# A change to a kernel

A Trainium2 kernel in raw Bass. Each change is traced through the code before it is run; then its result is given, and at the end why.

## The inputs

From the reference program:

~~~python
D_MODEL = 1024
BATCH = 1
SEQ = 1024
DEPTH = 1
DEC_BATCH = 8
DEC_SEQ = 1
PAST_LEN = 1024
PAGE_SIZE = 128
CHUNK = 128
A_GROUPS = 8
A_GROUP_DIM = 64
A_WIDTH = A_GROUPS * A_GROUP_DIM
HEAD_DIM = 64
HEADS_PER_GROUP = 4
DILATION_GROUPS = ((128, 1), (512, 4), (2048, 16))
N_DGROUPS = len(DILATION_GROUPS)
B_QK_WIDTH = N_DGROUPS * HEADS_PER_GROUP * HEAD_DIM
B_OUT_WIDTH = HEADS_PER_GROUP * HEAD_DIM
ROPE_THETA = 10000.0
IN_SPLITS = (A_WIDTH, 2 * A_WIDTH, 2 * A_WIDTH + B_QK_WIDTH, 2 * A_WIDTH + 2 * B_QK_WIDTH,
             2 * A_WIDTH + 3 * B_QK_WIDTH, 2 * A_WIDTH + 3 * B_QK_WIDTH + D_MODEL)
IN_WIDTH = 2 * A_WIDTH + 3 * B_QK_WIDTH + 2 * D_MODEL
N_EXPERT_GROUPS = 4
EXPERTS_PER_GROUP = 8
N_EXPERTS = N_EXPERT_GROUPS * EXPERTS_PER_GROUP
TOP_K = 2
D_EXPERT = 512
MOE_BLOCK = 128
EPS = 1e-6
kernel_name = 'gated_gmlp_dilated_swa_hiermoe_step'
~~~

The reference program's inputs, by name, type and shape:

~~~text
x_prompt: float32 [1, 1024, 1024]
x_sample: float32 [8, 1, 1024]
cache_kv_g0: float32 [1, 8, 128, 2, 4, 64]
cache_kv_g1: float32 [1, 8, 512, 2, 4, 64]
cache_kv_g2: float32 [1, 8, 1024, 2, 4, 64]
norm1_g: float32 [1, 1024]
w_in: float32 [1, 1024, 5376]
b_in: float32 [1, 5376]
a_ln_g: float32 [1, 512]
a_ln_b: float32 [1, 512]
w_spatial: float32 [1, 8, 128, 128]
b_spatial: float32 [1, 8, 128]
w_a_proj: float32 [1, 512, 1024]
w_b_proj: float32 [1, 256, 1024]
w_o: float32 [1, 1024, 1024]
norm2_g: float32 [1, 1024]
w_group_router: float32 [1, 1024, 4]
b_group_router: float32 [1, 4]
w_expert_router: float32 [1, 1024, 32]
b_expert_router: float32 [1, 32]
w_gate: float32 [1, 32, 1024, 512]
w_up: float32 [1, 32, 1024, 512]
w_down: float32 [1, 32, 512, 1024]
final_norm_g: float32 [1024]
~~~

## The kernel

This version passes the check below. Parts that the changes do not touch are left out, as marked.

~~~python
from contextlib import ExitStack, contextmanager
import numpy as np
import concourse.bass as bass
from concourse import mybir
from concourse.alu_op_type import AluOpType as ALU
ACT = mybir.ActivationFunctionType
F32 = mybir.dt.float32
F32R = mybir.dt.float32r
I32 = mybir.dt.int32
X = mybir.AxisListType.X
P = 128
D = 1024
KD = D // P
SEQ = 1024
NS = 8
TOK = SEQ + NS
NT = SEQ // P
TILES = NT + 1
PAST = 1024
AW = 512
NG = 3
DIL = (1, 4, 16)
WIN = (128, 512, 2048)
KEEP = tuple(min(w, SEQ) for w in WIN)
CACHED = (128, 128, 64)
H = 4
DH = 64
HW = H * DH
# ... lines 29 to 36 left out
NBMAX = NE + 2 * TOK // BLK
NONE = 1 << 12
assert NONE > 2 * TOK
CW = 256
AR = HW + 2 * H
COL_U, COL_VA, COL_Q, COL_K, COL_V = 0, AW, 2 * AW, 2 * AW + NG * HW, 2 * AW + 2 * NG * HW
COL_GA = 2 * AW + 3 * NG * HW
COL_GB = COL_GA + D
# ... lines 45 to 51 stand in the diff
NC1 = len(CHUNKS)
for _i in range(4):
    CHUNKS += [("ga", _i, COL_GA + _i * CW), ("gb", _i, COL_GB + _i * CW)]
NCH = len(CHUNKS)
TC = 344
NTC = TOK // TC
STEPS = []
for _c in range(NC1):
    if CHUNKS[_c][0] == "u":
        STEPS += [(_c, n, j) for n in range(2) for j in range(NTC)]
    else:
        STEPS += [(_c, t, 0) for t in range(TILES)]
NSTEP = len(STEPS)
FIRST_STEP = [min(i for i, s in enumerate(STEPS) if s[0] == c) for c in range(NC1)]
FIRST_STEP.append(NSTEP)
SPLIT_AT = [FIRST_STEP[c] + (6 if c == 0 else 1) for c in range(NC1)]
ATT = [(g, j) for g in range(NG) for j in range(NT)]
ATT_AT = [FIRST_STEP[4 * g + 3] + 1 + j for g, j in ATT]
AT_STEP = {s: a for a, s in enumerate(ATT_AT)}
def rows(t):
# ... lines 72 to 94 stand in the diff
        front = []
        def sem(name):
            front.append(nc.alloc_semaphore(name))
            return front[-1]
        def sem_b(name):
            return ctx.enter_context(nc.semaphore(name))
# ... lines 101 to 106 stand in the diff
        gl_d = scratch("first_gate_logits", (2 * 2, P, NTC, TC))
        x2_d = scratch("x_after_mix", (TOK, D))
        h2_d = scratch("moe_input", (TOK, D))
        ys_d = scratch("expert_rows", (2 * TOK, D))
        base = (nc.sbuf_base + 63) // 64 * 64
        top = nc.sbuf_usable_end
# ... lines 113 to 121 left out
        keep = Region(base)
        ident = keep("ident", [P, P])
        logits = keep("logits", [P, TILES, 36])
        gate2 = keep("gate2", [P, TILES, 2])
        blk = keep("block_table", [1, 2, NBMAX], I32)
        nblk = keep("n_blocks", [1, 2], I32)
        bcol = keep("bias_columns", [P, ZW // P])
        eps = keep("epsilon", [P, 1])
        mv = keep("va_moments", [P, TILES, 2])
        ss = keep("square_sums", [P, TILES])
        rstd = keep("rstd", [P, TILES])
        hh_at = keep.at
        r0 = Region(hh_at)
        hh = r0("h_T_hi", [P, KD, TOK], F32R)
        hl = r0("h_T_lo", [P, KD, TOK], F32R)
# ... lines 137 to 142 left out
        def bank(i):
            return psum[:, i, :]
# ... lines 145 to 154 left out
        x_rows = [a["x_prompt"][0, t * P:(t + 1) * P] for t in range(NT)] + \
                 [a["x_sample"].rearrange("b s d -> (b s) d")]
        kv_p = [out[2 + g].rearrange("l b s two h e -> (l b s) two (h e)") for g in range(NG)]
        kv_s = [out[5 + g].rearrange("l b s two h e -> (l b s) two (h e)") for g in range(NG)]
        v_chunk = out[8].rearrange("l b s c -> (l b s) c")
        r1 = Region(r1_at)
        va = r1("va", [P, TILES, AW])
        u_at = r1.at
        uT = r1("u_T", [P, 4, TOK])
        r1b_at = r1.at
# ... lines 165 to 170 stand in the diff
        probT = r1("prob_T", [P, 2 * H, P])
        rec = r1("record", [P, 4, AR])
        mask = r1("mask_band", [P, 2 * P])
        mask2 = r1("mask_residues", [P, P])
        lnst = r1("ln_stats", [P, 16])
        zr = r1("z_rows", [P, 2, HW])
        rot = r1("rotated", [P, 3, HW])
        ropet = r1("rope_term", [P, 2, HW])
# ... lines 179 to 197 left out
        s_cs = sem("cos_sin_in")
        s_wh = sem("w_hi_ready")
        s_wl = sem("w_lo_ready")
        s_pj = sem("projected")
        s_z = sem("z_rows_ready")
        s_fm = sem("feature_rows_ready")
        s_rope = sem("rotated_ready")
# ... lines 205 to 211 stand in the diff
        s_sb = sem("scores_masked")
        s_nm = sem("row_max_ready")
        s_ex = sem("prob_ready")
        s_pT = sem("prob_transposed")
        s_pTa = sem("prob_T_half0")
        s_pTb = sem("prob_T_half1")
        s_pv = sem("values_weighted")
# ... lines 219 to 222 left out
        RING = [i for i, (c, t, _) in enumerate(STEPS)
                if CHUNKS[c][0] in "qk" or (CHUNKS[c][0] == "v" and t == NT)]
        RPOS = {s: n for n, s in enumerate(RING)}
        def stores(i):
            c, t, _ = STEPS[i]
            kind, g, _ = CHUNKS[c]
            if t == NT:
                return 1 if kind == "q" else 2
# ... lines 231 to 238 stand in the diff
        ROTPOS = {s: n for n, s in enumerate(ROTATED)}
        EVICT_DVE = [i for i, s in enumerate(STEPS) if CHUNKS[s[0]][0] != "u"]
        DPOS = {s: n for n, s in enumerate(EVICT_DVE)}
        def wait_evicted(eng, i):
            if i in DPOS:
                eng.wait_ge(s_z, DPOS[i] + 1)
            else:
                eng.wait_ge(s_fm, i - len(EVICT_DVE) + 1)
        def with_prev(n):
            return sum(has_prev(*ATT[m]) for m in range(n))
        def rec_stored(n):
            return n // 4 + 1
        with nc.Block() as block:
            @block.sync
            def _(sp):
                def load_x(t):
                    if t >= 3:
                        sp.wait_ge(s_hT, t - 2)
                    sp.dma_start(xin[0:rows(t), t % 3, :], x_rows[t]).then_inc(s_x[t % 3], 16)
                def load_chunk(c):
                    kind, _, col = CHUNKS[c]
# ... lines 260 to 262 left out
                    if c < NC1 and kind != "u":
                        if c >= 2:
                            sp.wait_ge(s_z, DPOS[FIRST_STEP[c - 1] - 1] + 1)
# ... lines 266 to 269 left out
                sp.dma_start(brows[:], a["b_in"][0].rearrange("(j p) -> j p", p=P)).then_inc(s_const, 16)
                sp.dma_start(g1row[:], a["norm1_g"][0].partition_broadcast(P)).then_inc(s_const, 16)
                load_x(1)
                sp.dma_start(raw[:, 0], w_in_v[:, :, CHUNKS[0][2]:CHUNKS[0][2] + CW]).then_inc(s_w[0], 16)
                load_x(2)
                sp.dma_start(raw[:, 1], w_in_v[:, :, CHUNKS[1][2]:CHUNKS[1][2] + CW]).then_inc(s_w[1], 16)
# ... lines 276 to 281 stand in the diff
                    c, t, _ = STEPS[i]
                    kind, g, _ = CHUNKS[c]
                    if kind in "qk":
                        if stores(i):
                            sp.wait_ge(s_rope, ROTPOS[i] + 1)
                    elif t == NT:
                        sp.wait_ge(s_z, DPOS[i] + 1)
                    if i in RPOS:
                        s = RPOS[i] % 3
                        which = "qkv".index(kind)
                        if t == NT:
                            sp.dma_start(new_d[3 * g + which], rot[0:NS, s, :]).then_inc(s_ro[s], 16)
# ... lines 294 to 304 stand in the diff
                    sp.dma_start(perm_rows(att_d[g, 0:SEQ], g, j), rec[:, n % 4, :]) \
                      .then_inc(s_recd[n % 4], 16)
                for i in range(NSTEP + 3):
                    if i + 3 < TILES:
# ... lines 309 to 323 stand in the diff
                for s in range(3):
# ... lines 325 to 331 stand in the diff
                for i in ROTATED:
                    c, t, _ = STEPS[i]
# ... lines 334 to 340 stand in the diff
                    sin_hi = cs[0:r, t, DH + 32:2 * DH].unsqueeze(1).to_broadcast([r, H, 32])
                    t0 = ropet[0:r, 0, :].rearrange("p (h e) -> p h e", h=H)
                    t1 = ropet[0:r, 1, :].rearrange("p (h e) -> p h e", h=H)
                    pool.tensor_tensor(t0, z, cosb, ALU.mult).then_inc(s_pool, 1)
                    pool.tensor_tensor(t1[:, :, 0:32], z[:, :, 32:DH], sin_lo, ALU.mult).then_inc(s_pool, 1)
                    pool.tensor_tensor(t1[:, :, 32:DH], z[:, :, 0:32], sin_hi, ALU.mult).then_inc(s_pool, 1)
                    pool.wait_ge(s_pool, 3 * (n + 1))
                    if RPOS[i] >= 3:
                        old = RING[RPOS[i] - 3]
                        if old in TPOS:
                            pool.wait_ge(s_rT, TPOS[old] + 1)
                        if ring_stored(RPOS[old]):
                            pool.wait_ge(s_ro[slot], 16 * ring_stored(RPOS[old]))
                    pool.tensor_tensor(rot[0:r, slot, :], ropet[0:r, 0, :], ropet[0:r, 1, :], ALU.add) \
                        .then_inc(s_rope, 1)
                    pool.wait_ge(s_rope, n + 1)
            @block.scalar
            def _(act):
                def h_hi(t):
                    r = rows(t)
                    act.wait_ge(s_hT, t + 1)
                    for half in range(2):
                        src = bank(3 + 2 * (t % 2) + half).rearrange("p (k q) -> p k q", k=4)[:, :, 0:r]
                        nc.scalar.copy(hh[:, 4 * half:4 * half + 4, t * P:t * P + r], src).then_inc(s_hh, 1)
                def norm_root(t):
                    r = rows(t)
# ... lines 367 to 378 left out
                nc.scalar.copy(bcol[:], bank(0)[:, 0:ZW // P]).then_inc(s_bcol, 1)
                def split_hi(c):
                    act.wait_ge(s_w[c % 2], 16 * (c // 2 + 1))
                    if c >= 2:
                        act.wait_ge(s_pj, FIRST_STEP[c - 1])
# ... lines 384 to 390 left out
                for i in range(NSTEP + 3):
# ... lines 392 to 394 left out
                    if i < NSTEP and i == SPLIT_AT[STEPS[i][0]]:
                        split_hi(STEPS[i][0] + 1)
                    if i < NSTEP and CHUNKS[STEPS[i][0]][0] == "u":
                        c, n, j = STEPS[i]
                        f = 2 * CHUNKS[c][1] + n
                        act.wait_ge(s_pj, i + 1)
                        act.wait_ge(s_bcol, 1)
                        nc.scalar.activation(uT[:, f, j * TC:(j + 1) * TC], bank(i % 2)[:, 0:TC],
                                             ACT.Gelu_apprx_tanh,
                                             bias=bcol[:, COL_U // P + f:COL_U // P + f + 1]).then_inc(s_fm, 1)
                    if i >= 2 and i - 2 in TPOS:
                        n = TPOS[i - 2]
# ... lines 407 to 414 stand in the diff
                        nc.scalar.copy(probT[:, 0:H, :].rearrange("p a q -> p (a q)"), bank(5)).then_inc(s_pTa, 1)
                    if i in AT_STEP:
                        b = AT_STEP[i]
                        g, j = ATT[b]
                        k0 = 0 if has_prev(g, j) else P
                        act.wait_ge(s_nm, b + 1)
                        for h in range(H):
                            e = nc.scalar.activation(prob[:, h, k0:2 * P], prob[:, h, k0:2 * P], ACT.Exp,
                                                     bias=rec[:, b % 4, HW + h:HW + h + 1],
                                                     accum_out=rec[:, b % 4, HW + H + h:HW + H + h + 1])
                        e.then_inc(s_ex, 1)
                    if i >= 1 and i - 1 < NSTEP and CHUNKS[STEPS[i - 1][0]][0] == "va":
                        c, t, _ = STEPS[i - 1]
                        half = va[0:rows(t), t, CHUNKS[c][1] * CW:(CHUNKS[c][1] + 1) * CW]
# ... lines 429 to 431 left out
            def _(dve):
                link = chain_of(dve, s_dve)
                nc.vector.memset(eps[:], EPS).then_inc(s_eps, 1)
                nc.vector.memset(logits[:, NT, :], 0.0).then_inc(s_eps, 1)
# ... lines 436 to 442 left out
                def h_lo(t):
                    r = rows(t)
                    for half in range(2):
                        dve.wait_ge(s_hh, 2 * t + half + 1)
                        src = bank(3 + 2 * (t % 2) + half).rearrange("p (k q) -> p k q", k=4)[:, :, 0:r]
                        cols = slice(t * P, t * P + r)
                        ks = slice(4 * half, 4 * half + 4)
                        nc.vector.tensor_tensor(hl[:, ks, cols], src, hh[:, ks, cols].bitcast(F32),
                                                ALU.subtract).then_inc(s_hl, 1)
                def norm_rows(t):
                    r = rows(t)
# ... lines 454 to 464 left out
                for i in range(NSTEP + 3):
                    if i + 2 < TILES:
                        norm_rows(i + 2)
                    if i < NSTEP and i == SPLIT_AT[STEPS[i][0]]:
                        split_lo(STEPS[i][0] + 1)
                    if i in DPOS:
                        c, t, _ = STEPS[i]
                        kind, g, _ = CHUNKS[c]
                        r = rows(t)
                        dve.wait_ge(s_pj, i + 1)
                        dve.wait_ge(s_b[c % 2], 16 * (c // 2 + 1))
                        if kind in "qk":
                            if ROTPOS[i] >= 2:
                                dve.wait_ge(s_rope, ROTPOS[i] - 1)
                            dst = zr[0:r, ROTPOS[i] % 2, :]
# ... lines 480 to 495 stand in the diff
                    if i + 2 < TILES:
                        h_lo(i + 2)
                    if i >= 2 and i - 2 in AT_STEP:
                        b = AT_STEP[i - 2]
                        dve.wait_ge(s_pv, b + 1)
                        nc.vector.tensor_copy(rec[:, b % 4, 0:HW], bank(7)[:, 0:HW]).then_inc(s_rec, 1)
# ... lines 502 to 507 left out
                    if i in AT_STEP:
# ... lines 509 to 525 left out
                        nc.vector.tensor_reduce(rec[:, b % 4, HW:HW + H], prob[:, :, k0:2 * P], X, ALU.max,
                                                negate=True).then_inc(s_nm, 1)
                    if i >= 2 and i - 2 < NSTEP and CHUNKS[STEPS[i - 2][0]][:2] == ("va", 1):
                        t = STEPS[i - 2][1]
                        r = rows(t)
# ... lines 531 to 536 left out
            def _(pe):
                pe.wait_ge(s_const, 16 * 3)
                nc.tensor.transpose(bank(0)[:, 0:ZW // P], brows[:], ident[0:ZW // P, 0:ZW // P]).then_inc(s_bT, 1)
                def norm_T(t):
                    r = rows(t)
# ... lines 542 to 544 left out
                    for k in range(KD):
                        dst = bank(3 + 2 * (t % 2) + k // 4)[:, (k % 4) * P:(k % 4) * P + r]
                        m = nc.tensor.transpose(dst, xin[0:r, t % 3, k * P:(k + 1) * P], ident[0:r, 0:r])
# ... lines 548 to 550 left out
                def project(i):
                    c, t, j = STEPS[i]
                    kind, g, _ = CHUNKS[c]
# ... lines 554 to 557 left out
                    if i == FIRST_STEP[c]:
# ... lines 559 to 561 left out
                    for k in range(KD):
                        H_, L_ = wh[:, c % 2, k], wl[:, c % 2, k]
                        if kind == "u":
                            dst = bank(i % 2)[:, 0:TC]
                            xs = (hh[:, k, j * TC:(j + 1) * TC], hl[:, k, j * TC:(j + 1) * TC])
                            H_, L_ = H_[:, t * P:(t + 1) * P], L_[:, t * P:(t + 1) * P]
# ... lines 568 to 575 stand in the diff
                                                 stop=(k == KD - 1 and n == 2))
                    m.then_inc(s_pj, 1)
                for i in range(NSTEP + 3):
                    if i < NSTEP:
                        project(i)
                    if i + 2 < TILES:
                        norm_T(i + 2)
                    if i >= 2 and i - 2 in TPOS:
                        n = TPOS[i - 2]
                        pe.wait_ge(s_rope, ROTPOS[i - 2] + 1)
                        if n:
                            pe.wait_ge(s_qk, n)
                        for pair in range(2):
                            m = nc.tensor.transpose(bank(2)[:, pair * P:(pair + 1) * P],
                                                    rot[:, RPOS[i - 2] % 3, pair * P:(pair + 1) * P], ident[:])
                        m.then_inc(s_rT, 1)
                    if i >= 2 and i - 2 in AT_STEP:
# ... lines 593 to 598 stand in the diff
                            pe.wait_ge(s_rec, b)
                        for h in range(H):
                            vcols = slice(h * DH, (h + 1) * DH)
                            m = nc.tensor.matmul(bank(7)[:, vcols], probT[:, h], vg[:, j, vcols],
                                                 start=True, stop=not has_prev(g, j))
                            if has_prev(g, j):
                                m = nc.tensor.matmul(bank(7)[:, vcols], probT[:, H + h], vg[:, j - 1, vcols],
                                                     start=False, stop=True)
                        m.then_inc(s_pv, 1)
# ... lines 608 to 620 left out
                    if i in AT_STEP:
# ... lines 622 to 624 left out
                        pe.wait_ge(s_qk, 2 * NT * (g + 1))
                        if b:
                            pe.wait_ge(s_sb, 2 * b)
                        for h in range(H):
                            hp = slice(DH * (h % 2), DH * (h % 2) + DH)
# ... lines 630 to 634 left out
        sah = r2("s_a_T_hi", [P, 4, TOK], F32R)
        sal = r2("s_a_T_lo", [P, 4, TOK], F32R)
# ... lines 637 to 691 left out
        def gate_logits(act, s):
# ... lines 693 to 695 left out
            elif s >= MIX_STEPS.stop + 2:
                act.wait_ge(s_glo3[s % 2], 16 * ((s - MIX_STEPS.stop) // 2))
            nc.scalar.copy(glo[:, s % 2], gate_bank(s)).then_inc(s_gl, 1)
# ... lines 699 to 702 left out
        def gate_product(s, dst):
            u, n, j = GS[s]
            c, tok, col = NC1 + u, slice(j * TC, (j + 1) * TC), slice(n * P, (n + 1) * P)
            for k in range(KD):
                for i, (w_, x_) in enumerate(((wh, hh), (wh, hl), (wl, hh))):
                    m = nc.tensor.matmul(dst, w_[:, c % 2, k, col], x_[:, k, tok],
                                         start=(k == 0 and i == 0), stop=(k == KD - 1 and i == 2))
            m.then_inc(s_gt, 1)
        with nc.Block() as block:
            @block.sync
            def _(sp):
# ... lines 714 to 730 left out
                sp.dma_start(v_chunk, va[0:NS, NT, :]).then_inc(s_vno, 16)
                sp.wait_ge(s_vno, 16)
            @block.gpsimd
            def _(pool):
                pool.wait_ge(s_mc, 16 * 8)
                for t in range(TILES):
                    r = rows(t)
# ... lines 738 to 742 left out
            def _(act):
                nc.scalar.activation(mv[:, 0:NT, 1], mv[:, 0:NT, 1], ACT.Sqrt, bias=eps[:]).then_inc(s_sd, 1)
                nc.scalar.activation(mv[0:NS, NT, 1:2], mv[0:NS, NT, 1:2], ACT.Sqrt,
# ... lines 746 to 750 left out
                for t in range(TILES):
                    r = rows(t)
                    act.wait_ge(s_sa, t + 1)
                    nc.scalar.copy(sah[:, :, t * P:t * P + r],
                                   sar[:, 0:4 * r].rearrange("p (m q) -> p m q", m=4)).then_inc(s_sah, 1)
            @block.vector
            def _(dve):
                link = chain_of(dve, s_dve2)
                dve.wait_ge(s_sd, 2)
                nc.vector.reciprocal(mv[:, 0:NT, 1], mv[:, 0:NT, 1]).then_inc(s_ri, 1)
                nc.vector.reciprocal(mv[0:NS, NT, 1:2], mv[0:NS, NT, 1:2]).then_inc(s_ri, 1)
                dve.wait_ge(s_ri, 2)
                for t in range(TILES):
                    r = rows(t)
# ... lines 765 to 774 left out
                for t in range(TILES):
                    r = rows(t)
                    cols = slice(t * P, t * P + r)
                    sa4 = sar[:, 0:4 * r].rearrange("p (m q) -> p m q", m=4)
                    ps4 = bank(t % 2)[:, 0:4 * r].rearrange("p (m q) -> p m q", m=4)
                    if t == NT:
                        dve.wait_ge(s_vn, TILES)
                        dve.wait_ge(s_sal, NT)
                        v8 = sar[0:NS, :].rearrange("p (g c) -> p g c", g=8)
                        link(nc.vector.tensor_tensor(v8, va[0:NS, NT, :].rearrange("p (g c) -> p g c", g=8),
# ... lines 785 to 799 left out
            def _(pe):
# ... lines 801 to 808 left out
                for t in range(NT):
# ... lines 810 to 812 left out
                    for g in range(8):
                        dst = bank(t % 2)[64 * (g % 2):64 * (g % 2) + 64, (g // 2) * P:(g // 2 + 1) * P]
                        m = nc.tensor.matmul(dst, va[:, t, g * 64:(g + 1) * 64], wsT[:, g, :], start=True, stop=True)
                    m.then_inc(s_mx, 1)
                pe.wait_ge(s_smix, 1)
                for m4 in range(4):
                    m = nc.tensor.transpose(bank(NT % 2)[:, m4 * NS:(m4 + 1) * NS], sar[0:NS, m4 * P:(m4 + 1) * P],
# ... lines 820 to 822 left out
        kc = r3("cached_kv", [P, NS, 2 * HW])
        qb = r3("sample_q_rows", [P, NS, HW])
        us = r3("sample_values", [H, NS, HW])
        r3b = Region(r2b_at)
        oh_ = r3b("o_T_hi", [P, 2, TOK], F32R)
        ol_ = r3b("o_T_lo", [P, 2, TOK], F32R)
        cmb_at = r3b.at
        cmb = r3b("records", [P, 2, NG, AR])
        ocm = r3b("combined_rows", [P, HW])
# ... lines 832 to 836 left out
        new = r3r("sample_new", [NS, 9, HW])
# ... lines 838 to 840 left out
        sst = r3r("sample_row_stats", [NS * H, NG, 2])
# ... lines 842 to 864 left out
        with nc.Block() as block:
            @block.sync
            def _(sp):
# ... lines 868 to 884 left out
                for g in range(NG):
                    if g + 1 < NG:
# ... lines 887 to 890 left out
                    for h in range(H):
                        sp.dma_start(att_d[g, SEQ:TOK, h * DH:(h + 1) * DH],
# ... lines 893 to 896 left out
                for t in range(NG + 1, NT):
                    load_records(t)
                sp.wait_ge(s_uso, 16 * 6 * NG)
                sp.wait_ge(s_oc, NT - 1)
                sp.dma_start(cmb[0:NS, 0, :, 0:HW], att_d[:, SEQ:TOK, 0:HW].rearrange("g b c -> b g c")) \
                    .then_inc(s_scu, 16)
                for n in range(2):
                    sp.dma_start(st6[:, n, 0:NG, :], stat_d[:, n].rearrange("g (b h) -> b g h", h=H)) \
# ... lines 905 to 912 left out
            def _(act):
                def group_exp(g):
# ... lines 915 to 921 left out
                    for half in range(2):
                        u = nc.scalar.copy(us[:, 4 * half:4 * half + 4, :].rearrange("p b c -> p (b c)"),
                                           psum[0:H, 2 * half:2 * half + 2, :].rearrange("p b c -> p (b c)"))
                    u.then_inc(s_us, 1)
                for t in range(TILES + 1):
                    if t < NG:
# ... lines 928 to 930 left out
                    if t < TILES:
                        n = 6 if t == NT else NG
                        r = rows(t)
                        act.wait_ge(s_cdf, t + 1)
                        nc.scalar.activation(wgt[0:r, 0:n], nrm[0:r, 0:n], ACT.Exp).then_inc(s_cw, 1)
                    if t:
                        r = rows(t - 1)
                        cols = slice((t - 1) * P, (t - 1) * P + r)
                        act.wait_ge(s_oT, t)
                        nc.scalar.copy(oh_[:, :, cols], bank(6)[:, 0:2 * r].rearrange("p (a q) -> p a q", a=2)) \
                            .then_inc(s_oh, 1)
                    if NG <= t < len(ATT_STEPS):
# ... lines 943 to 945 left out
            def _(dve):
                link = chain_of(dve, s_cd)
                def group_scores(g):
# ... lines 949 to 953 left out
                    link(nc.vector.tensor_tensor(kc[0:nk, :, 0:HW], kc[0:nk, :, 0:HW], qb[0:nk], ALU.mult))
                    nc.vector.tensor_reduce(ssc[0:nk, :],
                                            kc[0:nk, :, 0:HW].rearrange("p b (h e) -> p b h e", h=H),
# ... lines 957 to 968 left out
                def combine(t):
                    r = rows(t)
                    if t < NT:
                        n = NG
                        dve.wait_ge(s_cm[t % 2], 16 * (t // 2 + 1))
                        rec_ = cmb[:, t % 2]
                        nm, ls = rec_[:, :, HW:HW + H], rec_[:, :, HW + H:AR]
                    else:
# ... lines 977 to 980 left out
                        q3 = new[:].rearrange("p (g w) c -> p g w c", g=NG)
                        link(nc.vector.tensor_tensor(q3[:, :, 0, :], q3[:, :, 0, :], q3[:, :, 1, :], ALU.mult))
                        link(nc.vector.tensor_reduce(st6[:, 0, NG:6, :],
                                                     q3[:, :, 0, :].rearrange("p g (h e) -> p g h e", h=H),
                                                     X, ALU.add))
                        link(nc.vector.tensor_scalar(st6[:, 0, NG:6, :], st6[:, 0, NG:6, :], -SCALE, None,
                                                     ALU.mult))
                        link(nc.vector.memset(st6[:, 1, NG:6, :], 1.0))
# ... lines 989 to 1000 left out
                    u4 = rec_[:, :, 0:HW].rearrange("p g (h e) -> p g h e", h=H)
                    link(nc.vector.tensor_tensor(u4, u4, w[:, 0:NG].unsqueeze(3).to_broadcast([r, NG, H, DH]),
# ... lines 1003 to 1005 left out
                    red = nc.vector.tensor_reduce(ocm[0:r, :], rec_[:, :, 0:HW].rearrange("p g c -> p c g"),
                                                  X, ALU.add)
                    if t < NT:
                        red.then_inc(s_oc, 1)
                    else:
                        link(red)
                        vs = new[:].rearrange("p (g w) c -> p g w c", g=NG)
                        for g in range(NG):
                            v3 = vs[:, g, 2, :].rearrange("p (h e) -> p h e", h=H)
                            link(nc.vector.tensor_tensor(v3, v3, w[:, NG + g].unsqueeze(2)
                                                         .to_broadcast([NS, H, DH]), ALU.mult))
                            add = nc.vector.tensor_tensor(ocm[0:NS, :], ocm[0:NS, :], vs[:, g, 2, :], ALU.add)
                            if g < NG - 1:
                                link(add)
                        add.then_inc(s_oc, 1)
                for t in range(TILES + 1):
                    if t < NG:
# ... lines 1023 to 1026 left out
                    if t:
                        r = rows(t - 1)
                        cols = slice((t - 1) * P, (t - 1) * P + r)
# ... lines 1030 to 1033 left out
            def _(pe):
                for t in range(TILES):
                    if t < len(ATT_STEPS):
                        early_gates(pe, ATT_STEPS[t])
                    if t < NG:
# ... lines 1039 to 1051 left out
                        for b in range(NS):
                            m = nc.tensor.matmul(bank(b // 2)[0:H, (b % 2) * HW:(b % 2 + 1) * HW],
                                                 spT[0:nk, b * H:(b + 1) * H], kc[0:nk, b, HW:2 * HW],
                                                 start=True, stop=True)
                        m.then_inc(s_spv, 1)
                    r = rows(t)
# ... lines 1058 to 1068 left out
        mrg = r4("merged_T", [P, 2, TOK])
# ... lines 1070 to 1085 left out
        with nc.Block() as block:
            @block.sync
            def _(sp):
                def load_unit(u):
                    if u:
                        sp.wait_ge(s_abl, u)
                    cols = slice((u // 2) * CW, (u // 2 + 1) * CW)
# ... lines 1093 to 1105 left out
                for u in range(NU):
                    if u + 1 < NU:
                        load_unit(u + 1)
                    if u + 2 < NU:
                        c = NC1 + u + 2
                        sp.wait_ge(s_wl, c - 1)
                        sp.dma_start(raw[:, c % 2], w_in_v[:, :, CHUNKS[c][2]:CHUNKS[c][2] + CW]) \
# ... lines 1113 to 1127 left out
            def _(act):
                def unit_hi(u):
# ... lines 1130 to 1132 left out
                    nc.scalar.copy(abh[:, u % 2, 0:proj_k(u)], abr[:, 0:proj_k(u)]).then_inc(s_abh, 1)
# ... lines 1134 to 1151 left out
            def _(dve):
# ... lines 1153 to 1158 left out
                for s, (u, n, j) in enumerate(GS):
# ... lines 1160 to 1164 left out
                    dst = mrg[:, n, j * TC:(j + 1) * TC]
                    dve.wait_ge(s_sg, s + 1)
                    dve.wait_ge(s_pr, s + 1)
                    if u % 2 == 0:
                        if u:
                            dve.wait_ge(s_mo[n], 16 * (u // 2))
                        nc.vector.tensor_tensor(dst, bank(2 + s % 2)[:, 0:TC], sig[:, s % 2], ALU.mult) \
                            .then_inc(s_gp, 1)
                    else:
# ... lines 1174 to 1178 left out
                        nc.vector.tensor_tensor(dst, dst, prd[:, nm % 2], ALU.add).then_inc(s_mg, 1)
                        nm += 1
            @block.tensor
            def _(pe):
                for s, (u, n, j) in enumerate(GS):
                    tok, col = slice(j * TC, (j + 1) * TC), slice(n * P, (n + 1) * P)
# ... lines 1185 to 1253 left out
        with nc.Block() as block:
            @block.sync
            def _(sp):
# ... lines 1257 to 1259 left out
                def load_tile(t):
                    r = rows(t)
# ... lines 1262 to 1282 left out
                for t in range(TILES):
                    r = rows(t)
# ... lines 1285 to 1298 left out
            def _(act):
                def tile_hi(t):
                    r = rows(t)
# ... lines 1302 to 1304 left out
                    nc.scalar.copy(mth[:, t % 2, :, 0:r], mtr[:, t % 2, :, 0:r]).then_inc(s_mth, 1)
                def wo_hi(c):
                    act.wait_ge(s_wo[c % 2], 16 * (c // 2 + 1))
                    nc.scalar.copy(woh[:, :, c * CW:(c + 1) * CW], raw[:, c % 2]).then_inc(s_woh, 1)
# ... lines 1309 to 1313 left out
                for t in range(TILES + 1):
                    if t + 1 < TILES:
                        tile_hi(t + 1)
                    if t < TILES:
                        r = rows(t)
# ... lines 1319 to 1321 left out
                    if t:
                        r = rows(t - 1)
# ... lines 1324 to 1326 left out
                        for half in range(2):
                            nc.scalar.copy(h2T[:, (t - 1) % 2, 4 * half:4 * half + 4, 0:r],
# ... lines 1329 to 1331 left out
            def _(dve):
                link = chain_of(dve, s_c5)
                def tile_lo(t):
                    r = rows(t)
# ... lines 1336 to 1348 left out
                for t in range(TILES + 2):
                    if t + 1 < TILES:
                        tile_lo(t + 1)
                    if t < TILES:
                        r = rows(t)
# ... lines 1354 to 1357 left out
                        for half in range(2):
                            cols = slice(512 * half, 512 * half + 512)
# ... lines 1360 to 1373 left out
                    if t >= 2:
                        r = rows(t - 2)
# ... lines 1376 to 1379 left out
            def _(pe):
                def router(t):
                    r = rows(t)
# ... lines 1383 to 1391 left out
                for t in range(TILES + 2):
                    if t < TILES:
                        r = rows(t)
# ... lines 1395 to 1397 left out
                        for half in range(2):
                            cols = slice(512 * half, 512 * half + 512)
# ... lines 1400 to 1409 left out
                    if 1 <= t <= TILES:
                        r = rows(t - 1)
# ... lines 1412 to 1520 left out
        with nc.Block() as block:
# ... lines 1522 to 1538 left out
            def _(pool):
# ... lines 1540 to 1549 left out
                def gather(b):
# ... lines 1551 to 1558 left out
                    pool.indirect_dma_start(xg[:], None, h2_d[:, :],
                                            bass.IndirectOffsetOnAxis(ap=idx[:], axis=0),
                                            bounds_check=TOK - 1, oob_is_err=False).then_inc(s_xg, 16)
                def scatter(b):
# ... lines 1563 to 1571 left out
                    pool.indirect_dma_start(ys_d[:, :], bass.IndirectOffsetOnAxis(ap=odx[:], axis=0),
                                            yb[:], None, bounds_check=2 * TOK - 1,
# ... lines 1574 to 1585 left out
            def _(act):
                def split_hi(m, b):
                    with if_fresh(act, b):
                        e = expert_of(act, b)
                        for u in (2 * m, 2 * m + 1):
# ... lines 1591 to 1593 left out
                            nc.scalar.copy(weh[:, u], wraw[:, SLOT[u]]).then_inc(s_uh[m], 1)
# ... lines 1595 to 1611 left out
                def hidden_hi(b):
                    act.wait_ge(s_hT7, b + 1)
                    nc.scalar.copy(hTh[:].rearrange("p k q -> p (k q)"), bank(4)).then_inc(s_th, 1)
                def out_rows(b):
# ... lines 1616 to 1618 left out
                    for half in range(2):
                        nc.scalar.copy(yb[:, 512 * half:512 * half + 512], bank(5 + half)).then_inc(s_y, 1)
# ... lines 1621 to 1640 left out
            def _(dve):
# ... lines 1642 to 1696 left out
                first = scn[:, 1 - cur, :]
# ... lines 1698 to 1854 left out
        with nc.Block() as block:
            @block.sync
            def _(sp):
                for t in range(TILES):
                    r = rows(t)
                    sp.dma_start(y1[0:r, t, :], ys_d[t * P:t * P + r]).then_inc(s_fi[t], 16)
                    sp.dma_start(y2[0:r, t, :], ys_d[TOK + t * P:TOK + t * P + r]).then_inc(s_fi[t], 16)
# ... lines 1862 to 1906 left out
def _constants():
# ... lines 1908 to 1916 left out
    for g, d in enumerate((1, 4, NT)):
        order = tokens.reshape(SEQ // d, d).T.reshape(-1)
# ... lines 1919 to 1946 left out
~~~

## The check

Each version is built for the chip and then run in the instruction-level simulator with its race detector on. The run must end, and the outputs must be finite and agree with the reference within bounds. A version can fail by a data race, a semaphore race, a deadlock, NaN or inf, wrong values, a read of memory that it has not written, or a refusal by the build. The simulator fills memory that was never written with NaN and refuses most reads of bytes that still belong to an earlier tile. The race detector takes semaphore waits and drains, with what follows from them, as order. Queue order serves between TensorE's matmuls and transposes, except in the row-tile case below; on another engine it does not order a compute instruction's write after an earlier compute instruction's read, whatever the distance. It also counts as data races, when nothing orders them, two engines on one PSUM bank and 32-partition quadrant, reads included; two matmuls from different row tiles of one tiling mode into one bank and quadrant; and two Pool instructions in which different Q7 cores both read or both write the same 16 partitions, the cores being counted from each operand's start partition. A wait on an engine's compute instruction covers its earlier compute instructions. Most reads of SBUF or PSUM bytes last written under another tensor's name are refused, padding included.

## Change 1, to the kernel above

~~~diff
--- before.py
+++ after.py
@@ -45,7 +45,7 @@
 ZW = COL_GB + D
 CHUNKS = []
 for _g in range(NG):
-    CHUNKS += [("q", _g, COL_Q + _g * HW), ("k", _g, COL_K + _g * HW), ("v", _g, COL_V + _g * HW)]
+    CHUNKS += [("v", _g, COL_V + _g * HW), ("q", _g, COL_Q + _g * HW), ("k", _g, COL_K + _g * HW)]
     if _g < 2:
         CHUNKS.append(("va", _g, COL_VA + _g * CW))
 CHUNKS += [("u", i, COL_U + i * CW) for i in range(2)]
@@ -72,23 +72,34 @@
     return P if t < NT else NS
 def has_prev(g, j):
     return (g == 0 and j > 0) or (g == 1 and j % 2 == 1)
-def perm_cols(ap, g, t):
-    if t == NT:
-        return ap[:, SEQ:TOK]
+def token_cols(t):
+    return slice(t * P, t * P + rows(t))
+def place_cols(ap, g, t):
     if g == 0:
-        return ap[:, t * P:(t + 1) * P]
+        return ap[:, :, t * P:(t + 1) * P]
+    n = 4 if g == 1 else NT
+    return ap.rearrange("p a (r i) -> p a r i", r=n)[:, :, :, t * P // n:(t + 1) * P // n]
+def by_residue(ap, g):
+    if g == 0:
+        return ap
+    return ap.rearrange("p a (i r) -> p a r i", r=4 if g == 1 else NT)
+def gather_rows(ap, g):
+    if g == 0:
+        return ap.rearrange("(j p) c -> p j c", p=P)
     if g == 1:
-        return ap[:, 0:SEQ].rearrange("p (i r) -> p r i", r=4)[:, t // 2, (t % 2) * P:(t % 2 + 1) * P]
-    return ap[:, 0:SEQ].rearrange("p (i r) -> p r i", r=NT)[:, t, :]
-def perm_rows(ap, g, t, keep=SEQ):
+        return ap.rearrange("(f p r) c -> p r f c", p=P, r=4)
+    return ap.rearrange("(p r) c -> p r c", r=NT)
+def perm_rows(ap, g, t):
     if g == 0:
-        return ap[t * P - (SEQ - keep):(t + 1) * P - (SEQ - keep)]
+        return ap[t * P:(t + 1) * P]
     if g == 1:
-        first = (t % 2) * P - (SEQ - keep) // 4
-        return ap.rearrange("(i r) c -> r i c", r=4)[t // 2, first:first + P]
+        return ap.rearrange("(i r) c -> r i c", r=4)[t // 2, (t % 2) * P:(t % 2 + 1) * P]
     return ap.rearrange("(i r) c -> r i c", r=NT)[t]
 def keeps(g, t):
-    return t < NT and (g == 2 or (g == 1 and t % 2 == 1) or (g == 0 and t == NT - 1))
+    return t < NT and t * P >= SEQ - KEEP[g]
+def kept_rows(ap, g, t):
+    first = t * P - (SEQ - KEEP[g])
+    return ap[first:first + P]
 def build(nc, a, out):
     ctx = ExitStack()
     with ctx:
@@ -101,6 +112,7 @@
         def scratch(name, shape, dt=F32):
             return nc.dram_tensor(name, shape, dt, kind="Internal").ap()
         att_d = scratch("att_records", (NG, TOK, AR))
+        v_d = scratch("v_rows", (NG, SEQ, HW))
         new_d = scratch("sample_qkv", (NG * 3, NS, HW))
         stat_d = scratch("sample_stats", (NG, 2, NS * H))
         mt_d = scratch("merged_T", (D, TOK))
@@ -165,6 +177,7 @@
         qT = r1("q_T", [P, 2, SEQ])
         kT = r1("k_T", [P, 2, SEQ])
         vg = r1("v_group", [P, NT, HW])
+        vn = r1("v_natural", [P, 4, HW])
         cs = r1("cos_sin", [P, TILES, 2 * DH])
         brow = r1("bias_row", [P, 2, CW])
         prob = r1("prob", [P, H, 2 * P])
@@ -205,7 +218,8 @@
         s_rT = sem("rotated_transposed")
         s_qk = sem("qk_T_ready")
         s_ro = [sem(f"rotated_stored{i}") for i in range(3)]
-        s_vo = sem("v_group_stored")
+        s_vo = [sem(f"v_rows_stored{i}") for i in range(4)]
+        s_vg = sem("v_group_in")
         s_gelu = sem("va_gelu_done")
         s_ln = sem("va_moments_ready")
         s_sc = sem("scores_ready")
@@ -231,8 +245,8 @@
             return 1 if kind == "k" and keeps(g, t) else 0
         def ring_stored(n):
             return sum(stores(RING[m]) for m in range(n % 3, n + 1, 3))
-        def v_stored(g):
-            return sum(keeps(gg, t) for gg in range(g + 1) for t in range(NT))
+        def v_stored(n):
+            return sum(1 + keeps(m // NT, m % NT) for m in range(n % 4, n + 1, 4))
         TRANSPOSED = [i for i in RING if STEPS[i][1] < NT and CHUNKS[STEPS[i][0]][0] in "qk"]
         TPOS = {s: n for n, s in enumerate(TRANSPOSED)}
         ROTATED = [i for i in RING if CHUNKS[STEPS[i][0]][0] in "qk"]
@@ -276,6 +290,7 @@
                 for c in range(2):
                     sp.dma_start(brow[:, c], a["b_in"][0, CHUNKS[c][2]:CHUNKS[c][2] + CW].partition_broadcast(P)) \
                       .then_inc(s_b[c], 16)
+                sp.dma_start(cs[:], a["c_rope"][0].rearrange("t p c -> p t c")).then_inc(s_cs, 16)
                 sp.dma_start(mask[:], a["c_mask"]).then_inc(s_mask, 16)
                 sp.dma_start(mask2[:], a["c_mask2"]).then_inc(s_mask, 16)
                 def store_rows(i):
@@ -294,11 +309,20 @@
                             if kind != "q":
                                 sp.dma_start(kv_s[g][:, which - 1], rot[0:NS, s, :]).then_inc(s_ro[s], 16)
                         elif kind == "k" and keeps(g, t):
-                            sp.dma_start(perm_rows(kv_p[g][:, 0], g, t, KEEP[g]), rot[:, s, :]) \
+                            sp.dma_start(kept_rows(kv_p[g][:, 0], g, t), rot[:, s, :]) \
                               .then_inc(s_ro[s], 16)
-                    elif kind == "v" and keeps(g, t):
+                    elif kind == "v":
                         sp.wait_ge(s_z, DPOS[i] + 1)
-                        sp.dma_start(perm_rows(kv_p[g][:, 1], g, t, KEEP[g]), vg[:, t, :]).then_inc(s_vo, 16)
+                        sp.dma_start(v_d[g, t * P:(t + 1) * P], vn[:, t % 4, :]).then_inc(s_vo[t % 4], 16)
+                        if keeps(g, t):
+                            sp.dma_start(kept_rows(kv_p[g][:, 1], g, t), vn[:, t % 4, :]).then_inc(s_vo[t % 4], 16)
+                def load_values(g):
+                    for t in range(NT - 4, NT):
+                        sp.wait_ge(s_vo[t % 4], 16 * v_stored(NT * g + t))
+                    if g:
+                        sp.wait_ge(s_pv, NT * g)
+                    dst = vg[:].rearrange("p (r f) c -> p r f c", f=2) if g == 1 else vg[:]
+                    sp.dma_start(dst, gather_rows(v_d[g], g)).then_inc(s_vg, 16)
                 def store_record(n):
                     g, j = ATT[n]
                     sp.wait_ge(s_rec, n + 1)
@@ -309,15 +333,13 @@
                         load_x(i + 3)
                     c = STEPS[i][0] if i < NSTEP else None
                     if i < NSTEP and i == FIRST_STEP[c]:
-                        if CHUNKS[c][0] == "q":
-                            g = CHUNKS[c][1]
-                            if g:
-                                sp.wait_ge(s_rope, ROTPOS[FIRST_STEP[c - 2] - 1] + 1)
-                            sp.dma_start(cs[:], a["c_rope"][g].rearrange("t p c -> p t c")).then_inc(s_cs, 16)
                         if 1 <= c and c + 1 <= NC1:
                             load_chunk(c + 1)
                     if 2 <= i < NSTEP + 2:
                         store_rows(i - 2)
+                        c2, t2, _ = STEPS[i - 2]
+                        if CHUNKS[c2][0] == "k" and t2 == 0:
+                            load_values(CHUNKS[c2][1])
                     if i - 4 in AT_STEP:
                         store_record(AT_STEP[i - 4])
                 load_chunk(NC1 + 1)
@@ -325,7 +347,6 @@
                     sp.wait_ge(s_ro[s], 16 * ring_stored(max(n for n in range(len(RING)) if n % 3 == s)))
                 for s in range(4):
                     sp.wait_ge(s_recd[s], 16 * rec_stored(max(n for n in range(len(ATT)) if n % 4 == s)))
-                sp.wait_ge(s_vo, 16 * v_stored(NG - 1))
             @block.gpsimd
             def _(pool):
                 link = chain_of(pool, s_pool)
@@ -334,7 +355,7 @@
                     g, r, n = CHUNKS[c][1], rows(STEPS[i][1]), ROTPOS[i]
                     slot = RPOS[i] % 3
                     pool.wait_ge(s_z, DPOS[i] + 1)
-                    pool.wait_ge(s_cs, 16 * (g + 1))
+                    pool.wait_ge(s_cs, 16)
                     z = zr[0:r, n % 2, :].rearrange("p (h e) -> p h e", h=H)
                     cosb = cs[0:r, t, 0:DH].unsqueeze(1).to_broadcast([r, H, DH])
                     sin_lo = cs[0:r, t, DH:DH + 32].unsqueeze(1).to_broadcast([r, H, 32])
@@ -407,8 +428,10 @@
                         c, t, _ = STEPS[i - 2]
                         dst = qT if CHUNKS[c][0] == "q" else kT
                         act.wait_ge(s_rT, n + 1)
-                        nc.scalar.copy(dst[:, :, t * P:(t + 1) * P],
-                                       bank(2)[:, 0:2 * P].rearrange("p (a q) -> p a q", a=2)).then_inc(s_qk, 1)
+                        g = CHUNKS[c][1]
+                        nc.scalar.copy(place_cols(dst[:], g, t),
+                                       by_residue(bank(2)[:, 0:2 * P].rearrange("p (a q) -> p a q", a=2), g)) \
+                            .then_inc(s_qk, 1)
                     if i >= 1 and i - 1 in AT_STEP:
                         b = AT_STEP[i - 1]
                         act.wait_ge(s_pT, b + 1)
@@ -480,16 +503,16 @@
                         elif kind == "va":
                             dst = va[0:r, t, g * CW:(g + 1) * CW]
                         elif t < NT:
-                            if g and t == 0:
-                                dve.wait_ge(s_vo, 16 * v_stored(g - 1))
-                                dve.wait_ge(s_pv, NT * g)
-                            dst = vg[:, t, :]
+                            if NT * g + t >= 4:
+                                dve.wait_ge(s_vo[t % 4], 16 * v_stored(NT * g + t - 4))
+                            dst = vn[:, t % 4, :]
                         else:
-                            old = RING[RPOS[i] - 3]
-                            if old in TPOS:
-                                dve.wait_ge(s_rT, TPOS[old] + 1)
-                            if ring_stored(RPOS[old]):
-                                dve.wait_ge(s_ro[RPOS[i] % 3], 16 * ring_stored(RPOS[old]))
+                            if RPOS[i] >= 3:
+                                old = RING[RPOS[i] - 3]
+                                if old in TPOS:
+                                    dve.wait_ge(s_rT, TPOS[old] + 1)
+                                if ring_stored(RPOS[old]):
+                                    dve.wait_ge(s_ro[RPOS[i] % 3], 16 * ring_stored(RPOS[old]))
                             dst = rot[0:r, RPOS[i] % 3, :]
                         nc.vector.tensor_tensor(dst, bank(i % 2)[0:r, 0:CW], brow[0:r, c % 2, :],
                                                 ALU.add).then_inc(s_z, 1)
@@ -568,8 +591,7 @@
                             trio = ((H_, xs[0]), (H_, xs[1]), (L_, xs[0]))
                         else:
                             dst = bank(i % 2)[0:rows(t), 0:CW]
-                            order = g if kind in "qkv" else 0
-                            xs = (perm_cols(hh[:, k, :], order, t), perm_cols(hl[:, k, :], order, t))
+                            xs = (hh[:, k, token_cols(t)], hl[:, k, token_cols(t)])
                             trio = ((xs[0], H_), (xs[0], L_), (xs[1], H_))
                         for n, (st, mv) in enumerate(trio):
                             m = nc.tensor.matmul(dst, st, mv, start=(k == 0 and n == 0),
@@ -593,6 +615,8 @@
                         b = AT_STEP[i - 2]
                         g, j = ATT[b]
                         pe.wait_ge(s_pTa, b + 1)
+                        if j == 0:
+                            pe.wait_ge(s_vg, 16 * (g + 1))
                         if has_prev(g, j):
                             pe.wait_ge(s_pTb, with_prev(b + 1))
                         if b:
~~~

### Trace

1. Hunks in order.
 - CHUNKS: each group becomes v, q, k (then va).
 - Helpers: `perm_cols` goes. `token_cols`, `place_cols`, `by_residue`, `gather_rows` and `kept_rows` come. `keeps` changes.
 - New DRAM `v_d` (3,1024,256). New SBUF `vn` [128,4,256], 4 KiB per partition.
 - `s_vo` becomes four semaphores; `s_vg` is added; `v_stored` counts per slot.
 - `cs` is loaded once, in the preamble.
 - SP: v rows go to `v_d`, kept rows to `kv_p`, and `load_values` fills `vg`. The final `s_vo` wait goes.
 - Pool: waits `s_cs` 16.
 - ACT: copies bank 2 to `qT`/`kT` permuted.
 - DVE: v goes to `vn`; the last v tile gets a guard on RPOS.
 - PE: natural columns in `project`; an `s_vg` wait at j = 0.

2. Schedule. Steps: v0 0-8, q0 9-17, k0 18-26, va0 27-35, v1 36-44, q1 45-53, k1 54-62, va1 63-71, v2 72-80, q2 81-89, k2 90-98, u 99-110. `ATT_AT` uses chunks 3, 7, 11: 28-35, 64-71, 100-107. Is k ready at 28? k0 tile 7 is step 25. PE transposes it in trip 27 and ACT copies it in trip 27. PE trip 28 waits `s_qk` for `2 * NT * (g + 1)` = 16. Each supplier precedes that wait in its own queue, so no cycle forms.

3. `qT`/`kT` overwrite. q1 tile 0 is copied in trip 47, after `act.wait_ge(s_rT, n + 1)`. That transpose follows the group 0 scores (28-35) on PE, and a wait on an engine's compute instruction covers its earlier compute instructions. The write-after-read is closed.

4. Permutation. Group 1, t = 3: `place_cols` takes i from 96 to 128 in each of 4 residues, shape [128,2,4,32]. `by_residue` reads psum as (i r) with r = 4, also [128,2,4,32]. Token 384+4i'+r goes to r*256+96+i', the old permutation's place. Group 2, t = 7: n = 8, i 112 to 128, shape [128,2,8,16]. Group 0 is a plain slice. ACT may read PSUM and write SBUF, and dim 0 stays the partition. The strided read costs only speed.

5. Values. Group 1 gather: token = f*512+p*4+r, destination tile 2r+f. The old rule had tile j = 2r + half, row i%128, with i = f*128+p; equal. Group 2: token 8p+r to tile r, equal. Group 0 is natural. Shapes agree: [128,4,2,256] on both sides for group 1, [128,8,256] otherwise. The innermost run is 256 contiguous floats on both sides. Is the four-dimensional form of group 1 accepted by the builder? The destination steps partitions in dim 0 only. The Trainium skill does not say that four dims are refused for a plain DMA; this stays an uncertainty of the build.

6. `vn` slots. `v_stored(0)` = 1 and `v_stored(4)` = 2. `v_stored(7)` = 1+2 = 3, since only t = 7 is kept in group 0. At step 4 DVE waits `s_vo[0]` for 16; SP trip 2 issued that store after `s_z` 1. At step 36 (n = 8) DVE waits `v_stored(4)` = 32. At step 40 it waits `v_stored(8)` = 3, 48; SP issues it in trip 38. For n = 20, g = 2, t = 4, it waits `v_stored(16)`: m = 0, 4, 8, 12, 16 give 1+1+1+2+2 = 7. SP made 7 DMAs on that slot. A slot gets new DMAs only after DVE has waited for the full total, so two stores in flight cannot fill a wait ambiguously.

7. Early deadlock? DVE step 4 needs SP trip 2. SP trip 2 first does `load_x(5)`, which waits `s_hT` 3, supplied by `norm_T(2)` in PE trip 0. DVE step 6 needs SP trip 4, `load_x(7)`, `s_hT` 5, PE trip 2. The lag holds.

8. `load_values`. Group 0 runs in SP trip 20, after all v0 stores. The four waits use n = 4..7 and cover every `v_d[0]` row by cumulative count. Group 1, trip 56, waits `s_pv` 8; the last group 0 value product is PE trip 37. Group 2, trip 92, waits 16; the last is trip 73. So `vg` is not overwritten under a reader. PE trip 30 waits `s_vg` 16 at j = 0, trip 66 waits 32, trip 102 waits 48. Each later load is held behind `s_pv`, so the count is not ambiguous.

9. Removed final wait: which `kv_p` value stores does it leave open? The group 2 `load_values` waits totals that include kept stores of every group, and nothing is added to `s_vo` after it. Closed. `s_vg` at 48 is waited by PE in the block.

10. `rot` ring. v0 tile 8, step 8, is RPOS 0. The guard avoids `RING[-3]`. Pool at RPOS 3 has old = step 8, not in TPOS, and waits `s_ro[0]` for 32: `new_d` and `kv_s`, two stores. v1 tile 8 is RPOS 19; old RPOS 16 is k0 tile 6, in TPOS, so DVE waits `s_rT`. `ring_stored(16)` is 0: slot 1 holds no stored entry. v2 tile 8 is RPOS 38, old 35 is k1 tile 6, now kept; both waits apply.

11. Kept rows. Group 0, t = 7: first = 0. Group 1, t = 4..7: 0 to 384. Group 2: t*128. All lie inside KEEP. `stores` uses the new `keeps`, and k rows are stored in natural order as projected.

12. `cs`. Group 0's order in `_constants` is natural, matching natural rows now projected for all groups. Nothing overwrites `cs`, so a single wait of 16 suffices. `project` reads columns t*128 on, 8 wide at t = 8; the first chunk still consumes tile t at step t. Its waits are in left-out lines, but the columns equal those of the old first chunk.

13. Space. Visible r1 in bytes: va 18432, uT 16512, qT+kT+vg 24576, vn 4096, cs 4608, brow 2048, prob and probT 8192, rec 4224, masks 1536, stats 64, zr 2048, rot 3072, ropet 2048: 91456. hh and hl add 66048. The weight buffers and xin placement are in left-out lines, so the total cannot be formed. With 48 KiB of weight buffers and about 3 KiB kept it is near 209600 against about 212,800, if xin shares uT's bytes. It is a risk, not a finding.

14. Weighing. No printed line shows a race, cycle or wrong index. The riskiest access is the `vg` reload from `v_d`; it is closed by `sp.wait_ge(s_vo[t % 4], ...)`, `sp.wait_ge(s_pv, NT * g)` and `pe.wait_ge(s_vg, 16 * (g + 1))`. What remains is a refusal by the build, over the four-dimensional gather or space. The forecast is a pass.

Verdict before the run: it passes the check (chance of passing: 70 in 100).

### Result

The version passed the check. It also gave the right result on a Trainium2 chip.

## Why change 1 passed

A near version deadlocked:

~~~text
DeadlockException: Deadlock detected!
simulate(): machine quiescent with 48 timeline(s) still parked — deadlock:
  core 0 I-130: parked on SemWait { wait: SyncWait { sync_type: semaphore, id: 121, ant_name: Some("z_rows_ready"), wait_mode: sem_ge_imm, wait_value: Some(9), wait_reg: None }, receive_overhead_ns: 0 }
  core 0 I-1436: parked on SemWait { wait: SyncWait { sync_type: semaphore, id: 124, ant_name: Some("rotated_transposed"), wait_mode: sem_ge_imm, wait_value: Some(47), wait_reg: None }, receive_overhead_ns: 11 }
[cut]
~~~

From that version to this one:

~~~diff
--- before.py
+++ after.py
@@ -508,9 +508,10 @@
                             dst = vn[:, t % 4, :]
                         else:
-                            old = RING[RPOS[i] - 3]
-                            if old in TPOS:
-                                dve.wait_ge(s_rT, TPOS[old] + 1)
-                            if ring_stored(RPOS[old]):
-                                dve.wait_ge(s_ro[RPOS[i] % 3], 16 * ring_stored(RPOS[old]))
+                            if RPOS[i] >= 3:
+                                old = RING[RPOS[i] - 3]
+                                if old in TPOS:
+                                    dve.wait_ge(s_rT, TPOS[old] + 1)
+                                if ring_stored(RPOS[old]):
+                                    dve.wait_ge(s_ro[RPOS[i] % 3], 16 * ring_stored(RPOS[old]))
                             dst = rot[0:r, RPOS[i] % 3, :]
                         nc.vector.tensor_tensor(dst, bank(i % 2)[0:r, 0:CW], brow[0:r, c % 2, :],
~~~

The fragile place is the sample tile of `v0`, step 8. The change puts `v` first in each group, so this step is `RING[0]`. Before the change, `q` and `k` came first and the same tile had RPOS 18, so `RING[RPOS[i] - 3]` named entry 15.

Without `if RPOS[i] >= 3:`, Python reads `RING[-3]`. The ring has 57 entries (19 per group), so this is entry 54, `k2` tile 6, whose TPOS is 32 + 8 + 6 = 46. DVE would then wait for `s_rT` 47 before its ninth `s_z` increment. That transpose needs rows which DVE itself has yet to evict.

The message fits: `rotated_transposed` at 47 is this wait, and `z_rows_ready` at 9 is `DPOS[8] + 1`, likely SP in `load_chunk(2)`, which its trip 9 reaches before the store of step 8 in trip 10. The message names no engines, so which engine each instruction belongs to is likely, not shown.

The near version differs only in the guard. With it, step 8 writes a slot that nothing used before and needs no wait. Later `v` sample tiles have RPOS 19 and 38 and keep their waits.

The deciding rule comes from the code: a reuse wait must name an earlier user of the slot. Python's negative index supplies a later one.

The trace in hindsight. The forecast was right. Step 10 decided it: "The guard avoids `RING[-3]`", with RPOS 0, 19 and 38 all recounted correctly. It did not follow `RING[-3]` to `s_rT` 47, and step 14 ranked the `vg` reload as the riskiest access instead. 

The build and run settle two doubts: the four-dimensional gather of step 5 is accepted, and the space of step 13 fits. Step 13 rested on a guess about left-out buffers. Steps 7 and 12 rested partly on left-out lines for the `s_hT` increments and for the waits in `project`.

To carry over. When a change reorders the work that feeds a slot ring, recompute the ring position of each first user. Check that `RING[n - 3]` cannot go negative and turn a reuse wait into a wait on later work.
